# A change to a kernel

A Trainium2 kernel in raw Bass. Each change is traced through the code before it is run; then its result is given, and at the end why.

## The inputs

From the reference program:

~~~python
D_MODEL = 1024
BATCH = 1
SEQ = 256
DEPTH = 2
N_HEADS_A = 8
HEAD_DIM_A = 64
D_A = N_HEADS_A * HEAD_DIM_A
ATTN_PATTERNS = ((128, 1), (512, 4), (2048, 16))
ATTN_BLOCK = 128
NUM_BUCKETS = 32
MAX_DISTANCE = 2048
N_HEADS_M = 4
HEAD_DIM_M = 128
D_M = N_HEADS_M * HEAD_DIM_M
CONV_K = 4
MLSTM_CHUNK = 128
P_IN = 3 * D_A + 2 * D_M
D_FF = 2816
N_EXPERTS = 8
TOP_K = 2
D_FF_E = 3584
N_DENSE = (DEPTH + 1) // 2
N_MOE = DEPTH // 2
ALPHA = (2.0 * DEPTH) ** 0.25
BETA = (8.0 * DEPTH) ** -0.25
LN_EPS = 1e-5
CONV_CH = D_MODEL // 4
CONV_WIDTH = 31
MOBA_HEADS = 4
MOBA_HEAD_DIM = D_MODEL // 16
MOBA_WIDTH = MOBA_HEADS * MOBA_HEAD_DIM
MOBA_BLOCK = 256
MOBA_TOPK = 3
MOBA_Q_CHUNK = 64
GLA_HEADS = 4
GLA_WIDTH = D_MODEL // 2
GLA_DV = GLA_WIDTH // GLA_HEADS
GLA_DK = GLA_DV // 2
GLA_GATE_RANK = 16
GLA_TAU = 16.0
GLA_CHUNK = 32
MIX_WIDTH = CONV_CH + MOBA_WIDTH + GLA_WIDTH
FFN_CONV_WIDTH = 3
NORM_EPS = 1e-6
NEG_INF = -1e30
COL_A = 2 * CONV_CH
COL_B = 3 * MOBA_WIDTH
def setup_inputs(seed=0):
    out = dict(first_inputs(seed))
    for name, value in second_inputs(seed + 1).items():
        if name != "x":
            out[name + "_2"] = value
    return out
def setup_inputs(seed=0):
    import zlib
    import numpy as np
    out = dict(_drawn_inputs(seed))
    spreads = {}
    factors = {'b_gate': 8.0,
     'conv_b': 2.947,
     'm_norm_g': 6.485,
     'router_b': 7.921,
     'conv_b_2': 2.705,
     'conv_ln_b_2': 6.216,
     'gla_gate_b_2': 2.734,
     'ffn_conv_b_2': 3.057}
    for name, (base, spread) in spreads.items():
        noise = np.random.default_rng([zlib.crc32(name.encode()), seed]).standard_normal(out[name].shape)
        drawn = base * np.exp(spread * noise) if base else spread * noise
        out[name] = __import__('jax').numpy.asarray(drawn.astype(out[name].dtype))
    for name, factor in factors.items():
        out[name] = (out[name] * factor).astype(out[name].dtype)
    return out
~~~

## The kernel

This version passes the check below. Parts that the changes do not touch are left out, as marked.

~~~python
from contextlib import ExitStack
import numpy as np
import concourse.bass as bass
from concourse import mybir
ALU = mybir.AluOpType
ACT = mybir.ActivationFunctionType
F32 = mybir.dt.float32
F32R = mybir.dt.float32r
BF16 = mybir.dt.bfloat16
I32 = mybir.dt.int32
AX_X = mybir.AxisListType.X
P = 128
TT = 2
S = TT * P
D = 1024
KC = D // P
HALF = 512
NEG = -1e30
ALPHA = 4.0 ** 0.25
# ... lines 20 to 27 left out
D_FF = 2816
E_N, D_FF_E = 8, 3584
CW = 31
HB, HDB = 4, 64
GH, GDK, GDV = 4, 64, 128
# ... lines 33 to 38 left out
UW = KC * 256
STEP = 3
FFC = 256
MIX1_UNITS = 27
DENSE_STEPS = D_FF // FFC
MOE_STEPS = D_FF_E // FFC
LAYER1_UNITS = MIX1_UNITS + STEP * DENSE_STEPS
EXPERT_UNITS = STEP * MOE_STEPS
MIX2_UNITS = 15
LAYER2_UNITS = MIX2_UNITS + STEP * DENSE_STEPS
MOE_UNIT0 = LAYER1_UNITS + MIX1_UNITS
BLOCK2_UNIT0 = 2 * MIX1_UNITS + STEP * DENSE_STEPS + E_N * EXPERT_UNITS
# ... lines 51 to 63 left out
def constants():
    parts = {}
    def put(name, value):
# ... lines 67 to 95 left out
class Count:
    def __init__(self, const, terms=()):
        self.const, self.terms = const, tuple(terms)
    def __add__(self, n):
        if isinstance(n, Count):
            return Count(self.const + n.const, self.terms + n.terms)
        return Count(self.const + n, self.terms)
    def loop(self, register, step):
        return Count(self.const, self.terms + ((register, step),))
    def value(self, scale=1, plus=0):
        out = self.const * scale + plus
        for register, k in self.terms:
            out = register * (k * scale) + out
        return out
    def turns(self, ring):
        assert all(k % ring == 0 for _, k in self.terms)
        return Count(self.const // ring, [(r, k // ring) for r, k in self.terms])
# ... lines 113 to 120 left out
def spread(ap, axis, n):
    ap = ap.unsqueeze(axis)
    shape = list(ap.shape)
    shape[axis] = n
    return ap.to_broadcast(shape)
def build(nc, A, out):
    ctx = ExitStack()
    with ctx:
        def sb(name, shape, dt=F32, scope=None):
            return (scope or ctx).enter_context(nc.sbuf_tensor(name, shape, dt))
        S_ = Signals(nc, ctx)
# ... lines 132 to 144 left out
        zeros = sb("zeros", [32, HALF], BF16)
        stat = sb("stat", [P, 192])
        norm_gb = sb("norm_gb", [P, 2, D])
        K = {}
        def const_tile(name, group, scope=None):
# ... lines 150 to 156 left out
        ident, ones = K["ident"], K["ones"]
        with ExitStack() as b1:
            cst1 = const_tile("cst1", CONST1, b1)
            bias = sb("bias", [P, HA, S], scope=b1)
            with ExitStack() as m1:
# ... lines 162 to 192 left out
                with ExitStack() as s:
                    ga = sb("ga", [P, TT, FFC], scope=s)
                    gm = sb("gm", [P, TT, FFC], scope=s)
            relb = merged[0:BUCKETS, 0, :].rearrange("p (h m) -> p h m", h=HA)
            relrow = merged[0:BUCKETS, 1, 0:HA]
            with ExitStack() as s:
                sa = sb("sa", [P, 2, HALF], scope=s)
# ... lines 200 to 206 stand in the diff
                rb = sb("rb", [P, E_N], scope=s)
                lg = sb("lg", [P, TT, E_N], scope=s)
                cmp2 = sb("cmp2", [P, 2, E_N, E_N], scope=s)
                rt = sb("rt", [P, 6, TT, E_N], scope=s)
        with ExitStack() as b2:
# ... lines 212 to 246 left out
            with ExitStack() as s:
# ... lines 248 to 251 left out
                h2f = sb("h2f", [P, 2, HALF], scope=s)
                h2_hi = sb("h2_hi", [P, 2, 2, S], F32R, scope=s)
                h2_lo = sb("h2_lo", [P, 2, 2, S], F32R, scope=s)
# ... lines 255 to 261 stand in the diff
        def bank(b, *shape):
            n = int(np.prod(shape))
            v = ps[:, b:b + -(-n // HALF), :].rearrange("p b n -> p (b n)")[:, 0:n]
            if len(shape) == 2:
                v = v.rearrange("p (a b) -> p a b", a=shape[0])
# ... lines 267 to 272 stand in the diff
                slot = u.const % RAW
                sp.wait_ge(S_.lo_ready, u.value(plus=1))
                dst = raw[:, slot, 0:width].rearrange("p (k n) -> p k n", k=src.shape[1])
                sp.dma_start(dst, src).then_inc(raw_landed[slot], 16)
            def columns(w, c0, n):
                return w.rearrange("(k p) n -> p k n", p=P)[:, :, c0:c0 + n]
            def feed_forward(u, w13, w2, steps):
                hidden = steps * FFC
                def val(j):
                    return w13[:, 0:hidden].rearrange("(k p) (j n) -> p k j n", p=P, n=FFC)[:, :, j, :]
                def gat(j):
                    return w13[:, hidden:2 * hidden].rearrange("(k p) (j n) -> p k j n", p=P, n=FFC)[:, :, j, :]
                def down(j):
                    return w2.rearrange("(j c p) n -> p j c n", p=P, c=2)[:, j, :, :]
                load(u, val(0), UW)
                load(u + 1, gat(0), UW)
                pairs = (steps - 1) // 2
                with sp.Fori(0, pairs) as i:
                    for q in range(2):
                        at = (u + (2 + STEP * q)).loop(i, 2 * STEP)
                        load(at, val(i * 2 + (1 + q)), UW)
                        load(at + 1, gat(i * 2 + (1 + q)), UW)
                        load(at + 2, down(i * 2 + q), UW)
                for j in range(2 * pairs + 1, steps):
                    at = u + (2 + STEP * (j - 1))
                    load(at, val(j), UW)
                    load(at + 1, gat(j), UW)
                    load(at + 2, down(j - 1), UW)
                load(u + (STEP * steps - 1), down(steps - 1), UW)
            sp.dma_start(cst[:], A["const0"]).then_inc(S_.start_loaded, 16)
            sp.dma_start(cst1[:], A["const1"]).then_inc(S_.start_loaded, 16)
            sp.dma_start(cst_init[:], A["const3"]).then_inc(S_.start_loaded, 16)
            sp.dma_start(onehot_sb[:], A["onehot"]).then_inc(S_.start_loaded, 16)
            sp.dma_start(relrow, A["rel_bias"]).then_inc(S_.start_loaded, 16)
            sp.dma_start(x[:], A["x"][0].rearrange("(t p) d -> p t d", p=P)).then_inc(S_.start_loaded, 16)
            with sp.Fori(0, 2) as L:
# ... lines 309 to 318 left out
                for n, (c0, w) in enumerate(WO_UNITS):
                    load(u + (22 + n), columns(A["w_o"][L], c0, w), KC * w)
                with sp.If(L == 0):
                    feed_forward(Count(MIX1_UNITS), A["ffn_w13"][0], A["ffn_w2"][0], DENSE_STEPS)
                with sp.Else():
# ... lines 324 to 331 stand in the diff
                for n in range(4):
                    load(u + (11 + n), columns(A["w_out_2"][L], 256 * n, 256), UW)
                feed_forward(u + MIX2_UNITS, A["ffn_w_up_2"][L], A["ffn_w_down_2"][L], DENSE_STEPS)
            sp.wait_ge(S_.result_ready, 1)
            sp.dma_start(out[0].rearrange("(t p) d -> p t d", p=P), xn[:]).then_inc(S_.result_stored, 16)
            sp.wait_ge(S_.result_stored, 16)
        @block.gpsimd
        def _(pool):
# ... lines 340 to 349 left out
            def norm_params(g, b, before):
                pool.wait_ge(S_.xn_ready, before)
                pool.dma_start(norm_gb[:, 0, :], over(g, D)).then_inc(S_.norm_loaded, 16)
                if b is not None:
                    pool.dma_start(norm_gb[:, 1, :], over(b, D)).then_inc(S_.norm_loaded, 16)
            pool.wait_ge(S_.bias_done, 1)
            with pool.Fori(0, 2) as L:
# ... lines 357 to 365 left out
                pool.dma_start(norm_gb[:, 0, :], over(A["ln_g"][L, 0], D)).then_inc(S_.norm_loaded, 16)
                pool.dma_start(norm_gb[:, 1, :], over(A["ln_b"][L, 0], D)).then_inc(S_.norm_loaded, 16)
# ... lines 368 to 404 left out
        def _(pe):
            def unit_parts(u, k, n):
                pe.wait_ge(S_.lo_ready, u.value(plus=RAW + 1))
                slot = u.const % SPL
                return [w[:, slot, 0:k * n].rearrange("p (k n) -> p k n", k=k) for w in (w_hi, w_lo)]
            def product(out, lhs, rhs, first, last):
                pe.matmul(out, lhs[0], rhs[0], start=first, stop=False)
                pe.matmul(out, lhs[0], rhs[1], start=False, stop=False)
                return pe.matmul(out, lhs[1], rhs[0], start=False, stop=last)
# ... lines 414 to 439 left out
            def open_sums():
                for b in range(4):
                    pe.matmul(ps[:, b, :], zeros[:, 0:P], zeros[:], start=True, stop=False)
            def close_sums():
                for b in range(4):
                    m = pe.matmul(ps[:, b, :], zeros[:, 0:P], zeros[:], start=False, stop=True)
                m.then_inc(S_.sums_closed, 1)
            def feed_forward(u, steps, count, hh, hl, sig):
                def up(at, b):
                    project_T(at, b)
                def step_up(j, at, odd, dyn):
                    pe.wait_ge(sig["h_ready"], dyn.value(plus=1))
                    up(at, 4 + 2 * odd)
                    up(at + 1, 5 + 2 * odd)
                def down(at, odd, dyn):
                    pe.wait_ge(sig["h_lo_ready"], dyn.value(plus=1))
                    w = unit_parts(at, 2, D)
                    for c in range(2):
                        for t in range(TT):
                            for h in range(2):
                                m = pe_sum(ps[:, 2 * t + h, :], [v[:, odd, c, t * P:(t + 1) * P] for v in (hh, hl)],
                                           [v[:, c, h * HALF:(h + 1) * HALF] for v in w])
                    m.then_inc(S_.unit_used, 1)
                def pe_sum(o, lhs, rhs):
                    return product(o, lhs, rhs, False, False)
                step_up(0, u, 0, count)
                pairs = (steps - 1) // 2
                with pe.Fori(0, pairs) as i:
                    for q in range(2):
                        at = (u + (2 + STEP * q)).loop(i, 2 * STEP)
                        j = (count + (1 + q)).loop(i, 2)
                        step_up(None, at, (1 + q) % 2, j)
                        down(at + 2, q, j + -1)
                for j in range(2 * pairs + 1, steps):
                    at = u + (2 + STEP * (j - 1))
                    step_up(j, at, j % 2, count + j)
                    down(at + 2, (j - 1) % 2, count + (j - 1))
                down(u + (STEP * steps - 1), (steps - 1) % 2, count + (steps - 1))
# ... lines 478 to 506 left out
            def mixer1(L, u):
# ... lines 508 to 629 left out
                transpose_x(merged, L * 12 + 8)
                for n, (c0, w) in enumerate(WO_UNITS):
                    o = [ps[:, 2 * t + c0 // HALF, c0 % HALF:c0 % HALF + w] for t in range(TT)]
# ... lines 633 to 639 stand in the diff
                    for k in range(KC):
# ... lines 641 to 654 stand in the diff
                def bank_free(n):
                    if n >= 4:
                        pe.wait_ge(S_.proj2_out, L * 11 + (n - 3))
# ... lines 658 to 669 left out
                pe.transpose(ps[:, 7, 162:250], rows2[0:88, 2, :], ident[0:88, 0:88]).then_inc(S_.p2_cols_psum, 1)
# ... lines 671 to 766 left out
            pe.transpose(ps[:, 0, 0:P], ident, ident).then_inc(S_.unit_used, SPL)
            pe.wait_ge(S_.relb_ready, 1)
            for h in range(HA):
                m = pe.matmul(ps[:, h, 0:BUCKET_W], relb[:, h, :], onehot_sb[:], start=True, stop=True)
            m.then_inc(S_.bvec_psum, 1)
            pe.wait_ge(S_.bvec_ready, 1)
# ... lines 773 to 787 stand in the diff
        @block.scalar
        def _(act):
            def split(u, width=UW):
                act.wait_ge(raw_landed[u.const % RAW], u.turns(RAW).value(16, 16))
                act.wait_ge(S_.unit_used, u.value(plus=1))
                act.activation(w_hi[:, u.const % SPL, 0:width], raw[:, u.const % RAW, 0:width], ACT.Copy)\
                   .then_inc(S_.hi_ready, 1)
            def split_next(u):
                for n in range(AHEAD):
                    split(u + n)
            def used(u):
                act.wait_ge(S_.unit_used, u.value(plus=SPL + 1))
            def x_parts(count):
                for b in range(4):
                    act.wait_ge(S_.xT_psum, count + b + 1)
                    act.activation(xT_hi[:, 2 * b:2 * b + 2, :], bank(4 + b, 2, S), ACT.Copy).then_inc(S_.xT_hi_ready, 1)
            def y_parts(src, dst, psum, count, done):
                for b in range(2):
                    act.wait_ge(psum, count + b + 1)
                    act.activation(dst[:, 2 * b:2 * b + 2, :], bank(6 + b, 2, S), ACT.Copy).then_inc(done, 1)
# ... lines 808 to 810 left out
            def feed_forward(u, steps, count, hh, sig, gated):
                def step(j, at, odd, dyn, first):
                    if not first:
                        split(at + 1)
                        split(at + 2)
                    gated(at, odd, dyn)
                    split(at + (2 if first else 3))
                    act.wait_ge(sig["h_ready"], dyn.value(plus=3))
                    act.activation(hh[:, odd], sig["h"][:, odd].rearrange("p (c n) -> p c n", c=2), ACT.Copy)\
                       .then_inc(sig["h_hi_ready"], 1)
                step(0, u, 0, count, True)
                pairs = (steps - 1) // 2
                with act.Fori(0, pairs) as i:
                    for q in range(2):
                        step(None, (u + (2 + STEP * q)).loop(i, 2 * STEP), (1 + q) % 2, (count + (1 + q)).loop(i, 2), False)
                for j in range(2 * pairs + 1, steps):
                    step(j, u + (2 + STEP * (j - 1)), j % 2, count + j, False)
            def silu1(at, odd, dyn):
# ... lines 829 to 839 left out
            def mixer1(L, u):
# ... lines 841 to 886 left out
                act.activation(stat[:, 16:24], stat[:, 16:24], ACT.Ln, bias=1.0).then_inc(S_.f_ln, 1)
# ... lines 888 to 891 left out
                act.activation(stat[:, 80:96], stat[:, 80:96], ACT.Exp).then_inc(S_.dexp_ready, 1)
# ... lines 893 to 909 left out
                for n, (c0, w) in enumerate(WO_UNITS):
                    k = n + AHEAD
                    split(u + (22 + k), KC * WO_UNITS[k][1] if k < len(WO_UNITS) else UW)
                layer_norm_root(L * 3 + 2)
                x_parts(L * 12 + 8)
            def layer_norm_root(count):
                square_root(S_.sqrt_in, S_.sqrt_out, count, stat[:, 120:122])
# ... lines 917 to 925 stand in the diff
                def out(n):
                    split(u + (n + AHEAD))
                    used(u + n)
                out(0)
                act.activation(avT[:, :, CW - 1:], bank(0, 2, S), ACT.Copy).then_inc(S_.proj2_out, 1)
# ... lines 931 to 933 left out
                act.activation(cols2[:], ps[:, 7, 0:250], ACT.Copy).then_inc(S_.p2_cols_ready, 1)
                act.wait_ge(S_.g16_psum, L + 1)
                act.activation(gT[:], ps[0:16, 6, 0:S], ACT.Copy).then_inc(S_.g16_ready, 1)
                out(2)
                act.activation(qbT[:], bank(2, 2, S), ACT.Copy).then_inc(S_.proj2_out, 1)
                out(3)
                act.activation(kbT[:], bank(3, 2, S), ACT.Copy).then_inc(S_.proj2_out, 1)
                out(4)
                act.activation(vb[:], bank(0, TT, 256), ACT.Copy).then_inc(S_.proj2_out, 1)
                out(5)
                act.activation(qcT[:], bank(1, 2, S), ACT.Copy, scale=float(GDK) ** -0.5).then_inc(S_.proj2_out, 1)
                out(6)
                act.activation(kcT[:], bank(2, 2, S), ACT.Copy).then_inc(S_.proj2_out, 1)
                out(7)
                act.activation(vc[:, :, 0:256], bank(3, TT, 256), ACT.Copy).then_inc(S_.proj2_out, 1)
# ... lines 949 to 958 left out
                act.activation(vc[:, :, 256:512], bank(0, TT, 256), ACT.Copy).then_inc(S_.proj2_out, 1)
                out(9)
                act.activation(rT[:, 0:2, :], bank(1, 2, S), ACT.Silu).then_inc(S_.proj2_out, 1)
                out(10)
                act.activation(rT[:, 2:4, :], bank(2, 2, S), ACT.Silu).then_inc(S_.proj2_out, 1)
# ... lines 964 to 970 left out
                for h in range(HB):
# ... lines 972 to 974 left out
                    act.activation(pT2[:, h % 2], bank(6 + h % 2, 3, P), ACT.Copy).then_inc(S_.pT2_ready, 1)
                square_root(S_.sqrt2_in, S_.sqrt2_out, L * 5 + 2, stat[:, 112:120])
                act.wait_ge(S_.yb_psum, L + 1)
                act.activation(yA_hi[:, 2:4, :], bank(6, 2, S), ACT.Copy).then_inc(S_.yT2_hi_ready, 1)
                act.wait_ge(S_.kd_psum, L + 1)
                act.activation(kd[:].rearrange("p t c n -> p (t c n)"), ps[:, 0, :], ACT.Copy).then_inc(S_.kd_ready, 1)
# ... lines 981 to 989 left out
                act.activation(yA_hi[:, 0:2, :], cvT[:], ACT.Copy).then_inc(S_.yT2_hi_ready, 1)
                square_root(S_.sqrt2_in, S_.sqrt2_out, L * 5 + 4, rv[:])
                for q in range(2):
                    act.wait_ge(S_.oc_ready, L * 2 + (q + 1))
                    act.activation(yM_hi[:, 2 * q:2 * q + 2, :], oc[:, 2 * q:2 * q + 2, :], ACT.Copy).then_inc(S_.yT2_hi_ready, 1)
# ... lines 995 to 999 left out
            act.activation(stat[:, 0:1], ones[:, 0:1], ACT.Copy).then_inc(S_.hi_ready, RAW)
            act.wait_ge(S_.bvec_psum, 1)
            act.activation(bvec[:], ps[:, :, 0:BUCKET_W], ACT.Copy).then_inc(S_.bvec_ready, 1)
            for n in range(AHEAD):
                split(Count(n))
            with act.Fori(0, 2) as L:
                mixer1(L, Count(0).loop(L, LAYER1_UNITS))
                with act.If(L == 0):
                    feed_forward(Count(MIX1_UNITS), DENSE_STEPS, Count(0), hT_hi, F1, silu1)
# ... lines 1009 to 1021 stand in the diff
                with act.If(L == 0):
                    split_next(at + STEP * DENSE_STEPS)
                with act.Else():
                    act.nop()
            square_root(S_.sqrt2_in, S_.sqrt2_out, 11, stat[:, 120:122])
        @block.vector
        def _(dve):
            def split(u, width=UW):
                dve.wait_ge(S_.hi_ready, u.value(plus=RAW + 1))
                dve.tensor_tensor(w_lo[:, u.const % SPL, 0:width], raw[:, u.const % RAW, 0:width],
                                  w_hi[:, u.const % SPL, 0:width].bitcast(F32), ALU.subtract).then_inc(S_.lo_ready, 1)
            def split_next(u):
                for n in range(AHEAD):
                    split(u + n)
            def used(u):
                dve.wait_ge(S_.unit_used, u.value(plus=SPL + 1))
# ... lines 1038 to 1043 left out
            def y_parts(dst, hi, ready, count, done):
                for b in range(2):
                    dve.wait_ge(ready, count + b + 1)
                    dve.tensor_tensor(dst[:, 2 * b:2 * b + 2, :], bank(6 + b, 2, S), hi[:, 2 * b:2 * b + 2, :].bitcast(F32),
# ... lines 1048 to 1057 stand in the diff
                dve.drain()
                for t in range(TT):
                    dve.bn_aggr(col(146 + 2 * t, 2), col(122 + 12 * t, 12))
# ... lines 1061 to 1077 left out
            def rms_norm(count, norms, done):
# ... lines 1079 to 1082 left out
                dve.tensor_scalar(col(120, 2), col(120, 2), 1.0 / D, RMS_EPS, ALU.mult, ALU.add).then_inc(S_.sqrt2_in, 1)
# ... lines 1084 to 1090 left out
            def feed_forward(u, steps, count, hh, hl, sig, hidden):
                def step(at, odd, dyn, first):
                    if not first:
                        split(at + 1)
                        split(at + 2)
                    hidden(at, odd, dyn)
                    split(at + (2 if first else 3))
                    dve.wait_ge(sig["h_hi_ready"], dyn.value(plus=1))
                    dve.tensor_tensor(hl[:, odd], sig["h"][:, odd].rearrange("p (c n) -> p c n", c=2),
                                      hh[:, odd].bitcast(F32), ALU.subtract).then_inc(sig["h_lo_ready"], 1)
                step(u, 0, count, True)
                pairs = (steps - 1) // 2
                with dve.Fori(0, pairs) as i:
                    for q in range(2):
                        step((u + (2 + STEP * q)).loop(i, 2 * STEP), (1 + q) % 2, (count + (1 + q)).loop(i, 2), False)
                for j in range(2 * pairs + 1, steps):
                    step(u + (2 + STEP * (j - 1)), j % 2, count + j, False)
            def dense_hidden(at, odd, dyn):
# ... lines 1109 to 1124 stand in the diff
                return dve.tensor_tensor(sc, sc, spread(mx, 2, sc.shape[2]), ALU.subtract)
            def mixer1(L, u):
                dve.memset(xmT[:, :, 0:CONV_K - 1], 0.0)
# ... lines 1128 to 1130 left out
                for tile, heads, b, per, step in ((0, range(0, 8), 4, 4, 1), (1, range(0, 4), 6, 2, 2), (1, range(4, 8), 4, 2, 3)):
                    dve.wait_ge(S_.scores1, L * 3 + step)
# ... lines 1133 to 1158 left out
                for t, sc in enumerate((sc0, sc1)):
                    dve.wait_ge(S_.expd1, L * 2 + t + 1)
                    n = P * (t + 1)
                    dve.tensor_tensor(sc[:], sc[:], spread(K["wincount"][:, S - n:S], 1, HA), ALU.mult).then_inc(S_.prob1, 1)
# ... lines 1163 to 1257 left out
                dve.tensor_scalar(col(112, 8), col(112, 8), 1.0 / HDM, LN_EPS, ALU.mult, ALU.add).then_inc(S_.sqrt_in, 1)
# ... lines 1259 to 1267 left out
                def merge(c):
# ... lines 1269 to 1273 left out
                    dve.tensor_tensor(merged[:, :, c * FFC:(c + 1) * FFC], ga[:], gm[:], ALU.add).then_inc(S_.merged_ready, 1)
                    dve.drain()
                for m_, (kind, c) in enumerate(MERGE_UNITS):
                    split(u + (10 + m_ + AHEAD))
                    if kind in ("ga", "gm"):
                        used(u + (10 + m_))
                        i = kind == "gm"
                        dve.tensor_tensor((ga, gm)[i][:], bank(4 + gates % 4, TT, FFC),
                                          spread(bg[:, int(i), c * FFC:(c + 1) * FFC], 1, TT), ALU.add).then_inc(S_.gate_lin, 1)
# ... lines 1283 to 1287 left out
                    elif c and kind == "m":
                        used(u + (10 + m_))
                        merge(2)
                x_parts(L * 12 + 4)
                for n, (c0, w) in enumerate(WO_UNITS):
# ... lines 1293 to 1298 stand in the diff
                dve.wait_ge(S_.router_loaded, 32)
                dve.tensor_copy(rw_hi[:], rw_raw[:])
                dve.drain()
                dve.tensor_tensor(rw_lo[:], rw_raw[:], rw_hi[:].bitcast(F32), ALU.subtract).then_inc(S_.rw_split, 1)
# ... lines 1303 to 1305 left out
                for t in range(TT):
# ... lines 1307 to 1314 left out
                    dve.reduce_sum(rt[:, 1, t, :], cmp2[:, 0], AX_X)
                    dve.reduce_max(rt[:, 2, t, 0:1], lg[:, t, :], AX_X)
                    dve.drain()
# ... lines 1318 to 1323 stand in the diff
                dve.reduce_sum(col(100, 2), rt[:, 0], AX_X)
                dve.drain()
                dve.reciprocal(col(100, 2), col(100, 2))
# ... lines 1327 to 1338 stand in the diff
                x_parts(L * 8 + 24)
                for n in (0, 1):
                    split(u + (n + AHEAD))
# ... lines 1342 to 1437 left out
                for n in range(NCH - 1):
                    dve.wait_ge(S_.ds_psum, L * (NCH - 1) + (n + 1))
                    for c in range(2):
                        for half in range(2):
                            rows = slice(64 * half, 64 * half + 64)
                            add = bank(3 + n % 2, 2, S)[rows, c, half * GDV:(half + 1) * GDV]
# ... lines 1444 to 1489 left out
            def conv_ffn(L):
                def hidden(at, odd, dyn):
# ... lines 1492 to 1505 left out
                    dve.wait_ge(S_.ua_ready, dyn.value(plus=1))
                    columns(u_a, c_a[:, odd], 0).then_inc(S_.ca_ready, 1)
                    dve.wait_ge(S_.ug_ready, dyn.value(plus=1))
                    columns(u_g, c_g, 22)
                    dve.drain()
                    dve.wait_ge(S_.silu2_ready, dyn.value(plus=1))
# ... lines 1512 to 1515 left out
            dve.memset(stat[:, 1:2], 0.0).then_inc(S_.h1_ready, 2)
            dve.memset(stat[:, 2:3], 0.0).then_inc(S_.h2_ready, 2)
            dve.memset(stat[:, 3:4], 0.0).then_inc(S_.lo_ready, RAW)
            dve.wait_ge(S_.start_loaded, 96)
            dve.tensor_copy(relb, spread(relrow, 2, P)).then_inc(S_.relb_ready, 1)
            dve.wait_ge(S_.bias_loaded, 16 * HA)
            dve.tensor_tensor(bias[:], bias[:], spread(K["winmask"], 1, HA), ALU.add).then_inc(S_.bias_done, 1)
            dve.memset(stat[:, 4:5], 0.0).then_inc(S_.xn_ready, 1)
            for n in range(AHEAD):
                split(Count(n))
            with dve.Fori(0, 2) as L:
                mixer1(L, Count(0).loop(L, LAYER1_UNITS))
# ... lines 1528 to 1544 stand in the diff
                with dve.If(L == 0):
# ... lines 1546 to 1552 stand in the diff
            rms_norm(11, 80, S_.result_ready)
_OUTS = [((1, S, D), "float32")]
def kernel(**inputs):
# ... lines 1556 to 1562 left out
    A = {name: nc.dram_tensor(f"in_{name}", a.shape, mybir.dt.from_np(a.dtype), kind="ExternalInput").ap()
         for name, a in arrays.items()}
# ... lines 1565 to 1568 left out
~~~

## The check

Each version is built for the chip and then run in the instruction-level simulator with its race detector on. The run must end, and the outputs must be finite and agree with the reference within bounds. A version can fail by a data race, a semaphore race, a deadlock, NaN or inf, wrong values, a read of memory that it has not written, or a refusal by the build. The simulator fills memory that was never written with NaN and refuses most reads of bytes that still belong to an earlier tile.

## Change 1, to the kernel above

~~~diff
--- before.py
+++ after.py
@@ -200,7 +200,16 @@
                 hf = sb("hf", [P, 2, HALF], scope=s)
                 hT_hi = sb("hT_hi", [P, 2, 2, S], F32R, scope=s)
                 hT_lo = sb("hT_lo", [P, 2, 2, S], F32R, scope=s)
-                gateb = sb("gateb", [P, E_N, S], scope=s)
+                slot_of = sb("slot_of", [P, TT, 2 * E_N + 1], scope=s)
+                gate_of = sb("gate_of", [P, TT, 2 * E_N + 1], scope=s)
+                pick = sb("pick", [P, TT, P], scope=s)
+                pick_gate = sb("pick_gate", [P, TT, P], scope=s)
+                put = sb("put", [P, TT, P], scope=s)
+                xg_hi = sb("xg_hi", [P, KC, P], F32R, scope=s)
+                xg_lo = sb("xg_lo", [P, KC, P], F32R, scope=s)
+                eo = sb("eo", [P, D], scope=s)
+                y_sum = sb("y_sum", [P, TT, D], scope=s)
+                passes_sb = sb("passes_sb", [1, 1], I32, scope=s)
                 rw_raw = sb("rw_raw", [P, KC, E_N], scope=s)
                 rw_hi = sb("rw_hi", [P, KC, E_N], F32R, scope=s)
                 rw_lo = sb("rw_lo", [P, KC, E_N], F32R, scope=s)
@@ -255,7 +264,6 @@
         ps = ctx.enter_context(nc.psum_tensor("ps", [P, 8, HALF], F32))
         raw_landed = [ctx.enter_context(nc.semaphore(f"raw_landed{i}")) for i in range(RAW)]
         block = ctx.enter_context(nc.Block())
-        gcols = sa[:].rearrange("p b (e t n) -> p b e t n", e=2, t=TT)
         yb, qgT, kgT, kdT, sTm = vb, qcT, laT, cumT, dm
         F1 = {"h": hf, "h_ready": S_.h1_ready, "h_hi_ready": S_.h1_hi_ready, "h_lo_ready": S_.h1_lo_ready}
         F2 = {"h": h2f, "h_ready": S_.h2_ready, "h_hi_ready": S_.h2_hi_ready, "h_lo_ready": S_.h2_lo_ready}
@@ -267,6 +275,8 @@
             if len(shape) == 3:
                 v = v.rearrange("p (a b c) -> p a b c", a=shape[0], b=shape[1])
             return v
+        def block2_units(passes):
+            return Count(MOE_UNIT0, [(passes, E_N * EXPERT_UNITS)])
         @block.sync
         def _(sp):
             def load(u, src, width):
@@ -324,8 +334,16 @@
                     with sp.Fori(0, E_N) as e:
                         feed_forward(Count(MOE_UNIT0).loop(e, EXPERT_UNITS), A["exp_w13"][0][e], A["exp_w2"][0][e],
                                      MOE_STEPS)
+            sp.wait_ge(S_.passes_ready, 1)
+            passes = sp.value_load(passes_sb[0:1, 0:1], min_val=1, max_val=2)
+            with sp.If(passes == 2):
+                with sp.Fori(0, E_N) as e:
+                    feed_forward(Count(MOE_UNIT0 + E_N * EXPERT_UNITS).loop(e, EXPERT_UNITS), A["exp_w13"][0][e],
+                                 A["exp_w2"][0][e], MOE_STEPS)
+            with sp.Else():
+                sp.nop()
             with sp.Fori(0, 2) as L:
-                u = Count(BLOCK2_UNIT0).loop(L, LAYER2_UNITS)
+                u = block2_units(passes).loop(L, LAYER2_UNITS)
                 w_in = A["w_in_2"][L]
                 for n, c0 in enumerate(IN2_COLS):
                     load(u + n, columns(w_in, c0, 256), UW)
@@ -633,7 +651,6 @@
                     project_tok(u + (22 + n), o, x_chunks, w)
                 pe.wait_ge(S_.xn_ready, L * 2 + 2)
                 transpose_x(x, L * 12 + 12)
-                open_sums()
             def router():
                 pe.wait_ge(S_.rw_split, 1)
                 for t in range(TT):
@@ -641,14 +658,85 @@
                         m = product(ps[:, 4, 8 * t:8 * t + 8], [v[:, k, t * P:(t + 1) * P] for v in (xT_hi, xT_lo)],
                                     [v[:, k, :] for v in (rw_hi, rw_lo)], k == 0, k == KC - 1)
                 m.then_inc(S_.logits_psum, 1)
-                for q in range(4):
-                    pe.wait_ge(S_.gcols_ready, q + 1)
-                    for e in range(2):
+                pe.wait_ge(S_.chosen_ready, 1)
+                chosen = rt[:, 1]
+                pe.matmul(ps[:, 5, 0:8], K["before"], chosen[:, 0], start=True, stop=True)
+                pe.matmul(ps[:, 5, 8:16], K["before"], chosen[:, 1], start=True, stop=False)
+                pe.matmul(ps[:, 5, 8:16], ones, chosen[:, 0], start=False, stop=True)
+                pe.matmul(ps[:, 5, 16:24], ones, chosen[:, 0], start=True, stop=False)
+                pe.matmul(ps[:, 5, 16:24], ones, chosen[:, 1], start=False, stop=True).then_inc(S_.slots_psum, 1)
+            def experts(passes):
+                def dispatch(n):
+                    pe.wait_ge(S_.pick_ready, n.value(plus=1))
+                    pe.wait_ge(S_.y_added, n.value(plus=1))
+                    for k in range(KC):
                         for t in range(TT):
-                            m = pe.matmul(ps[:, 4 + q, e * S + t * P:e * S + (t + 1) * P], gcols[:, q % 2, e, t, :], ident,
+                            m = pe.matmul(bank(0, KC, P)[:, k, :], x[:, t, k * P:(k + 1) * P], pick[:, t, :],
+                                          start=t == 0, stop=t == TT - 1)
+                    m.then_inc(S_.xg_psum, 1)
+                def up(at, half):
+                    w = unit_parts(at, KC, FFC)
+                    for k in range(KC):
+                        m = product(ps[:, (6, 2)[half], 0:FFC], [v[:, k, :] for v in (xg_hi, xg_lo)],
+                                    [v[:, k, :] for v in w], k == 0, k == KC - 1)
+                    m.then_inc(S_.unit_used, 1)
+                def hidden_T(n):
+                    pe.wait_ge(S_.he_ready, n.value(plus=1))
+                    for c in range(2):
+                        m = pe.transpose(ps[:, 7, c * P:(c + 1) * P], hf[:, 0, c * P:(c + 1) * P], ident)
+                    m.then_inc(S_.heT_psum, 1)
+                def down(at, n):
+                    pe.wait_ge(S_.heT_lo_ready, n.value(plus=1))
+                    w = unit_parts(at, 2, D)
+                    for c in range(2):
+                        for h in range(2):
+                            m = product(ps[:, 4 + h, :], [v[:, 0, 0, c * P:(c + 1) * P] for v in (hT_hi, hT_lo)],
+                                        [v[:, c, h * HALF:(h + 1) * HALF] for v in w], False, False)
+                    m.then_inc(S_.unit_used, 1)
+                def step(at, n):
+                    pe.wait_ge(S_.silue_ready, n.value(plus=1))
+                    up(at, 0)
+                    hidden_T(n + -1)
+                    up(at + 1, 1)
+                dispatch(Count(0))
+                pe.wait_ge(S_.xg_lo_ready, 1)
+                with pe.Fori(0, passes * E_N) as e:
+                    item = Count(0).loop(e, 1)
+                    u, n = Count(MOE_UNIT0).loop(e, EXPERT_UNITS), Count(0).loop(e, MOE_STEPS)
+                    for t in range(TT):
+                        m = pe.transpose(ps[:, 7, S + t * P:S + (t + 1) * P], pick_gate[:, t, :], ident)
+                    m.then_inc(S_.put_psum, 1)
+                    pe.wait_ge(S_.xg_lo_ready, e + 1)
+                    for h in range(2):
+                        pe.matmul(ps[:, 4 + h, :], zeros[:, 0:P], zeros[:], start=True, stop=False)
+                    pe.wait_ge(S_.silue_ready, n.value(plus=1))
+                    up(u, 0)
+                    pe.wait_ge(S_.y_added, e + 1)
+                    up(u + 1, 1)
+                    pairs = (MOE_STEPS - 1) // 2
+                    with pe.Fori(0, pairs) as i:
+                        for q in range(2):
+                            at = (u + (2 + STEP * q)).loop(i, 2 * STEP)
+                            j = (n + (1 + q)).loop(i, 2)
+                            step(at, j)
+                            down(at + 2, j + -1)
+                    assert 2 * pairs + 2 == MOE_STEPS
+                    at, j = u + (2 + STEP * 2 * pairs), n + (MOE_STEPS - 1)
+                    step(at, j)
+                    dispatch(item + 1)
+                    down(at + 2, j + -1)
+                    hidden_T(j)
+                    down(at + 3, j)
+                    for h in range(2):
+                        m = pe.matmul(ps[:, 4 + h, :], zeros[:, 0:P], zeros[:], start=False, stop=True)
+                    m.then_inc(S_.eo_psum, 1)
+                    pe.wait_ge(S_.eo_ready, e * 2 + 2)
+                    pe.wait_ge(S_.put_ready, e + 1)
+                    for t in range(TT):
+                        for h in range(2):
+                            m = pe.matmul(ps[:, 2 * t + h, :], put[:, t, :], eo[:, h * HALF:(h + 1) * HALF],
                                           start=True, stop=True)
-                    m.then_inc(S_.gateb_psum, 1)
-                pe.wait_ge(S_.gateb_ready, 4)
+                    m.then_inc(S_.y_psum, 1)
             def mixer2(L, u):
                 pe.wait_ge(S_.xn_ready, L * 2 + 6)
                 transpose_x(xn, L * 8 + 28)
@@ -773,15 +861,16 @@
             with pe.Fori(0, 2) as L:
                 mixer1(L, Count(0).loop(L, LAYER1_UNITS))
                 with pe.If(L == 0):
+                    open_sums()
                     feed_forward(Count(MIX1_UNITS), DENSE_STEPS, Count(0), hT_hi, hT_lo, F1)
+                    close_sums()
                 with pe.Else():
                     router()
-                    with pe.Fori(0, E_N) as e:
-                        feed_forward(Count(MOE_UNIT0).loop(e, EXPERT_UNITS), MOE_STEPS,
-                                     Count(DENSE_STEPS).loop(e, MOE_STEPS), hT_hi, hT_lo, F1)
-                close_sums()
+                    pe.wait_ge(S_.passes_ready, 1)
+                    experts(pe.value_load(passes_sb[0:1, 0:1], min_val=1, max_val=2))
+            passes = pe.value_load(passes_sb[0:1, 0:1], min_val=1, max_val=2)
             with pe.Fori(0, 2) as L:
-                u = Count(BLOCK2_UNIT0).loop(L, LAYER2_UNITS)
+                u = block2_units(passes).loop(L, LAYER2_UNITS)
                 mixer2(L, u)
                 feed_forward(u + MIX2_UNITS, DENSE_STEPS, Count(0).loop(L, DENSE_STEPS), h2_hi, h2_lo, F2)
                 close_sums()
@@ -917,9 +1006,42 @@
             def router():
                 act.wait_ge(S_.rexp_in, 1)
                 act.activation(rt[:, 0], rt[:, 0], ACT.Exp).then_inc(S_.rexp_out, 1)
-                for q in range(4):
-                    act.wait_ge(S_.gateb_psum, q + 1)
-                    act.activation(gateb[:, 2 * q:2 * q + 2, :], bank(4 + q, 2, S), ACT.Copy).then_inc(S_.gateb_ready, 1)
+            def experts(passes):
+                def tokens(n):
+                    act.wait_ge(S_.xg_psum, n.value(plus=1))
+                    act.activation(xg_hi[:], bank(0, KC, P), ACT.Copy).then_inc(S_.xg_hi_ready, 1)
+                def silu(at, odd):
+                    used(at)
+                    act.activation(sa[:, odd, 0:FFC], ps[:, 6, 0:FFC], ACT.Silu).then_inc(S_.silue_ready, 1)
+                def hidden_part(n):
+                    act.wait_ge(S_.heT_psum, n.value(plus=1))
+                    act.activation(hT_hi[:, 0, 0, :], ps[:, 7, 0:S], ACT.Copy).then_inc(S_.heT_hi_ready, 1)
+                def step(at, odd, n):
+                    split(at + 1)
+                    split(at + 2)
+                    silu(at, odd)
+                    hidden_part(n + -1)
+                    split(at + 3)
+                act.activation(stat[:, 5:6], ones[:, 0:1], ACT.Copy).then_inc(S_.silue_ready, 1)
+                tokens(Count(0))
+                with act.Fori(0, passes * E_N) as e:
+                    item = Count(0).loop(e, 1)
+                    u, n = Count(MOE_UNIT0).loop(e, EXPERT_UNITS), Count(0).loop(e, MOE_STEPS)
+                    act.wait_ge(S_.put_psum, e + 1)
+                    act.activation(put[:], bank(7, 4, P)[:, 2:4, :], ACT.Copy).then_inc(S_.put_ready, 1)
+                    silu(u, 0)
+                    split(u + 2)
+                    pairs = (MOE_STEPS - 1) // 2
+                    with act.Fori(0, pairs) as i:
+                        for q in range(2):
+                            step((u + (2 + STEP * q)).loop(i, 2 * STEP), (1 + q) % 2, (n + (1 + q)).loop(i, 2))
+                    at, j = u + (2 + STEP * 2 * pairs), n + (MOE_STEPS - 1)
+                    step(at, 1, j)
+                    tokens(item + 1)
+                    hidden_part(j)
+                    split_next(u + EXPERT_UNITS)
+                    act.wait_ge(S_.eo_psum, e + 1)
+                    act.activation(eo[:, 0:HALF], ps[:, 4, :], ACT.Copy).then_inc(S_.eo_ready, 1)
             def mixer2(L, u):
                 square_root(S_.sqrt2_in, S_.sqrt2_out, L * 5 + 1, stat[:, 120:122])
                 x_parts(L * 8 + 24)
@@ -1009,13 +1131,12 @@
                     split_next(Count(LAYER1_UNITS))
                 with act.Else():
                     router()
-                    with act.Fori(0, E_N) as e:
-                        at = Count(MOE_UNIT0).loop(e, EXPERT_UNITS)
-                        feed_forward(at, MOE_STEPS, Count(DENSE_STEPS).loop(e, MOE_STEPS), hT_hi, F1, silu1)
-                        split_next(at + EXPERT_UNITS)
+                    act.wait_ge(S_.passes_ready, 1)
+                    experts(act.value_load(passes_sb[0:1, 0:1], min_val=1, max_val=2))
                 square_root(S_.sqrt_in, S_.sqrt_out, L * 3 + 3, stat[:, 120:122])
+            passes = act.value_load(passes_sb[0:1, 0:1], min_val=1, max_val=2)
             with act.Fori(0, 2) as L:
-                u = Count(BLOCK2_UNIT0).loop(L, LAYER2_UNITS)
+                u = block2_units(passes).loop(L, LAYER2_UNITS)
                 mixer2(L, u)
                 at = u + MIX2_UNITS
                 feed_forward(at, DENSE_STEPS, Count(0).loop(L, DENSE_STEPS), h2_hi, F2, conv2)
@@ -1048,10 +1169,11 @@
                                       ALU.subtract).then_inc(done, 1)
             def col(a, n=1):
                 return stat[:, a:a + n]
+            def add_to_x():
+                for t in range(TT):
+                    dve.scalar_tensor_tensor(x[:, t, :], x[:, t, :], ALPHA, bank(2 * t, D), ALU.mult, ALU.add)
+                dve.drain()
             def layer_norm(count, norms):
-                for t in range(TT):
-                    dve.scalar_tensor_tensor(x[:, t, :], x[:, t, :], ALPHA, bank(2 * t, D), ALU.mult, ALU.add)
-                dve.drain()
                 for t in range(TT):
                     for h in range(2):
                         dve.bn_stats(col(122 + 12 * t + 6 * h, 6), x[:, t, h * HALF:(h + 1) * HALF])
@@ -1109,16 +1231,6 @@
                 dve.wait_ge(S_.silu1_ready, dyn.value(plus=1))
                 used(at + 1)
                 dve.tensor_tensor(hf[:, odd], sa[:, odd], ps[:, 5 + 2 * odd, :], ALU.mult).then_inc(S_.h1_ready, 1)
-            def expert_hidden(e):
-                def hidden(at, odd, dyn):
-                    dve.wait_ge(S_.silu1_ready, dyn.value(plus=1))
-                    used(at + 1)
-                    dve.tensor_tensor(hf[:, odd], sa[:, odd], ps[:, 5 + 2 * odd, :], ALU.mult)
-                    dve.drain()
-                    h = hf[:, odd].rearrange("p (c n) -> p c n", c=2)
-                    g = gateb[:, bass.ds(e, 1), :].rearrange("p o n -> p (o n)")
-                    dve.tensor_tensor(h, h, spread(g, 1, 2), ALU.mult).then_inc(S_.h1_ready, 1)
-                return hidden
             def less_max(sc, mx):
                 dve.reduce_max(mx, sc, AX_X)
                 dve.drain()
@@ -1293,6 +1405,7 @@
                     k = n + AHEAD
                     split(u + (22 + k), KC * WO_UNITS[k][1] if k < len(WO_UNITS) else UW)
                 used(u + (MIX1_UNITS - 1))
+                add_to_x()
                 layer_norm(L * 3 + 2, L * 64 + 32)
                 x_parts(L * 12 + 8)
             def router():
@@ -1318,6 +1431,7 @@
                     dve.tensor_scalar(rt[:, 1, t, :], rt[:, 1, t, :], 2.0, None, ALU.is_lt)
                     m = dve.tensor_scalar(rt[:, 0, t, :], lg[:, t, :], rt[:, 2, t, 0:1], None, ALU.subtract)
                 m.then_inc(S_.rexp_in, 1)
+                dve.memset(stat[:, 6:7], 0.0).then_inc(S_.chosen_ready, 1)
                 dve.wait_ge(S_.rexp_out, 1)
                 dve.tensor_tensor(rt[:, 0], rt[:, 0], rt[:, 1], ALU.mult)
                 dve.drain()
@@ -1327,12 +1441,74 @@
                 dve.drain()
                 dve.tensor_tensor(rt[:, 0], rt[:, 0], spread(col(100, 2), 2, E_N), ALU.mult)
                 dve.drain()
-                for q in range(4):
-                    if q >= 2:
-                        dve.wait_ge(S_.gateb_psum, q - 1)
-                    for e in range(2):
-                        m = dve.tensor_copy(gcols[:, q % 2, e], spread(rt[:, 0, :, 2 * q + e], 2, P))
-                    m.then_inc(S_.gcols_ready, 1)
+                for b in range(2):
+                    dve.tensor_copy(gate_of[:, :, b * E_N:(b + 1) * E_N], rt[:, 0])
+                dve.wait_ge(S_.slots_psum, 1)
+                dve.tensor_tensor(rt[:, 3], rt[:, 1], bank(5, TT, E_N), ALU.mult)
+                dve.tensor_scalar(rt[:, 4], rt[:, 1], 4.0 * S, -4.0 * S, ALU.mult, ALU.add)
+                dve.reduce_max(col(102), ps[:, 5, 16:24], AX_X)
+                dve.drain()
+                dve.tensor_tensor(slot_of[:, :, 0:E_N], rt[:, 3], rt[:, 4], ALU.add)
+                dve.tensor_scalar(passes_sb[:], stat[0:1, 102:103], float(P), 1.0, ALU.is_gt, ALU.add).then_inc(S_.passes_ready, 1)
+                dve.drain()
+                dve.tensor_scalar(slot_of[:, :, E_N:2 * E_N], slot_of[:, :, 0:E_N], float(P), None, ALU.subtract)
+                dve.memset(slot_of[:, :, 2 * E_N:], -1.0)
+                dve.memset(gate_of[:, :, 2 * E_N:], 0.0)
+                dve.tensor_scalar(y_sum[:], x[:], ALPHA, None, ALU.mult).then_inc(S_.y_added, 1)
+                dve.drain()
+            def experts(passes):
+                def tokens_of(n):
+                    at = n.value()
+                    for t in range(TT):
+                        s = slot_of[:, t, bass.ds(at, 1)]
+                        dve.tensor_scalar(pick[:, t, :], K["iota"], s, None, ALU.is_equal)
+                        m = dve.tensor_scalar(pick_gate[:, t, :], K["iota"], s, gate_of[:, t, bass.ds(at, 1)],
+                                              ALU.is_equal, ALU.mult)
+                    m.then_inc(S_.pick_ready, 1)
+                def tokens(n):
+                    dve.wait_ge(S_.xg_hi_ready, n.value(plus=1))
+                    dve.tensor_tensor(xg_lo[:], bank(0, KC, P), xg_hi[:].bitcast(F32), ALU.subtract).then_inc(S_.xg_lo_ready, 1)
+                def hidden(at, odd):
+                    used(at + 1)
+                    dve.tensor_tensor(hf[:, 0, 0:FFC], sa[:, odd, 0:FFC], ps[:, 2, 0:FFC], ALU.mult).then_inc(S_.he_ready, 1)
+                def hidden_part(n):
+                    dve.wait_ge(S_.heT_hi_ready, n.value(plus=1))
+                    dve.tensor_tensor(hT_lo[:, 0, 0, :], ps[:, 7, 0:S], hT_hi[:, 0, 0, :].bitcast(F32), ALU.subtract)\
+                       .then_inc(S_.heT_lo_ready, 1)
+                def step(at, odd, n):
+                    split(at + 1)
+                    split(at + 2)
+                    hidden_part(n + -1)
+                    split(at + 3)
+                    dve.wait_ge(S_.silue_ready, n.value(plus=2))
+                    hidden(at, odd)
+                tokens_of(Count(0))
+                tokens(Count(0))
+                with dve.Fori(0, passes * E_N) as e:
+                    item = Count(0).loop(e, 1)
+                    u, n = Count(MOE_UNIT0).loop(e, EXPERT_UNITS), Count(0).loop(e, MOE_STEPS)
+                    split(u + 2)
+                    dve.wait_ge(S_.silue_ready, n.value(plus=2))
+                    hidden(u, 0)
+                    dve.wait_ge(S_.put_psum, e + 1)
+                    tokens_of(item + 1)
+                    pairs = (MOE_STEPS - 1) // 2
+                    with dve.Fori(0, pairs) as i:
+                        for q in range(2):
+                            step((u + (2 + STEP * q)).loop(i, 2 * STEP), (1 + q) % 2, (n + (1 + q)).loop(i, 2))
+                    at, j = u + (2 + STEP * 2 * pairs), n + (MOE_STEPS - 1)
+                    step(at, 1, j)
+                    tokens(item + 1)
+                    hidden_part(j)
+                    split_next(u + EXPERT_UNITS)
+                    dve.wait_ge(S_.eo_psum, e + 1)
+                    dve.tensor_copy(eo[:, HALF:], ps[:, 5, :]).then_inc(S_.eo_ready, 1)
+                    dve.wait_ge(S_.y_psum, e + 1)
+                    dve.tensor_tensor(y_sum[:].rearrange("p t n -> p (t n)"), y_sum[:].rearrange("p t n -> p (t n)"),
+                                      bank(0, TT * D), ALU.add).then_inc(S_.y_added, 1)
+                dve.drain()
+                dve.tensor_copy(x[:], y_sum[:])
+                dve.drain()
             def mixer2(L, u):
                 rms_norm(L * 5 + 1, L * 32 + 16, S_.xn_ready)
                 dve.memset(avT[:, :, 0:CW - 1], 0.0)
@@ -1528,17 +1704,16 @@
                 with dve.If(L == 0):
                     feed_forward(Count(MIX1_UNITS), DENSE_STEPS, Count(0), hT_hi, hT_lo, F1, dense_hidden)
                     split_next(Count(LAYER1_UNITS))
+                    dve.wait_ge(S_.sums_closed, 1)
+                    add_to_x()
                 with dve.Else():
                     router()
-                    with dve.Fori(0, E_N) as e:
-                        at = Count(MOE_UNIT0).loop(e, EXPERT_UNITS)
-                        feed_forward(at, MOE_STEPS, Count(DENSE_STEPS).loop(e, MOE_STEPS), hT_hi, hT_lo, F1, expert_hidden(e))
-                        split_next(at + EXPERT_UNITS)
-                dve.wait_ge(S_.sums_closed, L + 1)
+                    experts(dve.value_load(passes_sb[0:1, 0:1], min_val=1, max_val=2))
                 layer_norm(L * 3 + 3, L * 64 + 64)
             dve.wait_ge(S_.const2_loaded, 16)
+            passes = dve.value_load(passes_sb[0:1, 0:1], min_val=1, max_val=2)
             with dve.Fori(0, 2) as L:
-                u = Count(BLOCK2_UNIT0).loop(L, LAYER2_UNITS)
+                u = block2_units(passes).loop(L, LAYER2_UNITS)
                 mixer2(L, u)
                 at = u + MIX2_UNITS
                 feed_forward(at, DENSE_STEPS, Count(0).loop(L, DENSE_STEPS), h2_hi, h2_lo, F2, conv_ffn(L))
@@ -1546,7 +1721,7 @@
                     split_next(at + STEP * DENSE_STEPS)
                 with dve.Else():
                     dve.nop()
-                dve.wait_ge(S_.sums_closed, L + 3)
+                dve.wait_ge(S_.sums_closed, L + 2)
                 for t in range(TT):
                     dve.tensor_tensor(x[:, t, :], x[:, t, :], bank(2 * t, D), ALU.add)
                 dve.drain()
~~~

### Trace

1. The hunks, in order.
 - Allocation: `gateb` goes; `slot_of`, `gate_of`, `pick`, `pick_gate`, `put`, `xg_hi`, `xg_lo`, `eo`, `y_sum`, `passes_sb` arrive; alias `gcols` goes.
 - `block2_units(passes)`: unit base with a register term of 336 units.
 - SP: `passes_ready` wait, `value_load`, optional second set of expert loads.
 - PE: `open_sums` moves; `router` computes slots in bank 5; new `experts` uses banks 0-7 and `pick_ready`, `y_added`, `xg_psum`, `he_ready`, `heT_psum`, `put_psum`, `eo_psum`, `y_psum`.
 - ACT: new `experts` (`xg_hi_ready`, `silue_ready`, `heT_hi_ready`, `put_ready`, `eo_ready`).
 - DVE: `add_to_x` split out, `expert_hidden` removed, router writes slots and `passes_sb`, new `experts`, `sums_closed` counts changed.

2. Unit counts. `EXPERT_UNITS` = 3 * 14 = 42, so a pass is 336 units; `LAYER1_UNITS` = 27 + 33 = 60, `LAYER2_UNITS` = 48. Does a register term of 336 upset `turns`? 336 is a multiple of 42, and the passing code already loops units by 42, so any ring dividing 42 divides 336. With one pass `block2_units` gives MOE_UNIT0 + 336, which equals BLOCK2_UNIT0 (54 + 33 + 336 = 423 against 87 + 336 = 423). The counts agree.

3. `sums_closed`. The expert branch no longer calls `close_sums`, so layer 0 gives 1 and block 2 gives 2 and 3. The new DVE waits are `sums_closed, 1` and then `L + 2`, that is 2 and 3. These match.

4. Who writes `passes_sb` before the reads? DVE's `tensor_scalar(passes_sb[:], ... ALU.is_gt, ALU.add).then_inc(S_.passes_ready, 1)`. SP, PE and ACT each wait for `passes_ready` 1 before their first `value_load`. DVE has no wait, but three `dve.drain()` calls follow or surround it before `experts(dve.value_load(...))`, the last one closing the router. Each later load stands after an earlier ordered one on the same queue.

5. Router slots. PE waits `chosen_ready` 1, which DVE raises on a memset issued after the `rt[:, 1]` writes; the Trainium skill says VectorE's queue is strict FIFO. In bank 5 three groups open one after another: columns 0:8 are complete before 8:16 starts, and 8:16 before 16:24. The PSUM page says a first matmul clears written-bits and not data, so finished columns keep their values. DVE reads bank 5 only after `slots_psum` 1.

6. First dispatch, n = 0. `pe.wait_ge(S_.pick_ready, n.value(plus=1))` asks for 1: `tokens_of(Count(0))` raises it to 1. `pe.wait_ge(S_.y_added, n.value(plus=1))` asks for 1: the router's `dve.tensor_scalar(y_sum[:], x[:], ALPHA, ...).then_inc(S_.y_added, 1)` gives 1. Banks 0 and 1 are written, `xg_psum` = 1, ACT makes `xg_hi`, DVE makes `xg_lo`, and `xg_lo_ready` = 1. PE passes and enters the loop.

7. Loop start, e = 0. PE transposes `pick_gate` into bank 7 columns 256:512 and raises `put_psum` to 1. `silue_ready` is 1 from ACT's `stat[:, 5:6]` copy, so `up(u, 0)` runs on bank 6. `y_added` ≥ e + 1 = 1 holds, so `up(u + 1, 1)` runs on bank 2. ACT copies `put`, then `silu(u, 0)` raises `silue_ready` to 2; DVE waits n + 2 = 2, multiplies into `hf` and raises `he_ready` to 1. DVE then waits `put_psum` 1 and runs `tokens_of(item + 1)`: `pick_ready` = 2.

8. A middle step, j = 1. PE waits `silue_ready` 2, runs `up(at, 0)`, then `hidden_T(0)` waits `he_ready` 1, so DVE has left bank 2 before `up(at + 1, 1)` rewrites it. Could `hidden_T` write bank 7 while ACT still copies `put` from it? `he_ready` 1 follows `silue_ready` 2, which ACT raises after the `put` copy; that chain orders them. ACT's `hidden_part(0)` takes `heT_psum` 1, DVE's takes `heT_hi_ready` 1, and `down` waits `heT_lo_ready` 1. `hT_hi` is rewritten for step 1 only after `hidden_T(1)`, which PE issues behind `down(…, 0)`; the TensorE page states matmuls complete in program order. The pipeline advances to j = 13.

9. End of trip e = 0 on PE: `step(at, j)`, then `dispatch(item + 1)`. Here `item = Count(0).loop(e, 1)`, so `item + 1` has const 1 and term (e, 1). `n.value(plus=1)` is 1 + 1 + e = 2. `pick_ready` ≥ 2 holds from step 7. The other wait asks for `y_added` ≥ 2. What is its value?

10. The printed increments of `y_added` are two: the router's, giving 1, and the loop's last DVE line, `dve.tensor_tensor(y_sum..., bank(0, TT * D), ALU.add).then_inc(S_.y_added, 1)`. That line stands behind `dve.wait_ge(S_.y_psum, e + 1)`, for e = 0 a wait for 1. `y_psum` is raised by `m.then_inc(S_.y_psum, 1)` on PE, after `down(at + 2, …)`, `hidden_T(j)`, `down(at + 3, j)`, `eo_psum` and the `put` matmuls, all of them behind `dispatch(item + 1)` in PE's program. Sequencer waits hold the queue behind them, so PE never reaches them.

11. Could another engine free it? ACT goes from `step(at, 1, j)` into `tokens(item + 1)`, waiting `xg_psum` ≥ 2, which only that dispatch raises. DVE waits in `tokens(item + 1)` for `xg_hi_ready` 2, which comes from ACT. SP only loads weights. `y_added` is a name this change introduces, with its increments in the printed hunks, and no engine outside DVE raises it there. The cycle is PE (`y_added` 2) → DVE (`xg_hi_ready` 2) → ACT (`xg_psum` 2) → PE. Even with DVE past that point it would need `y_psum` 1 from PE.

12. Is the count itself read properly? The companion wait `pe.wait_ge(S_.y_added, e + 1)` in the same trip asks for 1 at e = 0, consistent with 1 initial count plus e sums. The dispatch asks one more than any sum finished by then, so every trip would stall and the first does.

13. Remaining places, briefly. All new PSUM operands belong to PE, ACT and DVE, which may touch PSUM; the `y_sum` add has one PSUM input. Final `x` copy follows the last dispatch through `xg_hi_ready`. Where names such as `K["before"]` and the signal list are made is left out; the verdict does not rest on them.

14. Forecast: no earlier race was found up to trip 0's end, and the stall in steps 9 to 11 occurs on every schedule, whether passes is 1 or 2. The run is expected to stop with PE waiting on `y_added` 2.

Verdict before the run: it deadlocks (chance of passing: 3 in 100).

### Result

The version deadlocked.

~~~text
DeadlockException: Deadlock detected!
simulate(): machine quiescent with 42 timeline(s) still parked — deadlock:
  core 0 I-1027: parked on SemWait { wait: SyncWait { sync_type: semaphore, id: 121, ant_name: Some("xn_ready"), wait_mode: sem_ge_imm, wait_value: Some(5), wait_reg: None }, receive_overhead_ns: 8 }
  core 0 I-3553: parked on SemWait { wait: SyncWait { sync_type: semaphore, id: 174, ant_name: Some("y_added"), wait_mode: sem_ge_reg, wait_value: None, wait_reg: Some("PE_tmp_3549") }, receive_overhead_ns: 29 }
  core 0 I-5738: parked on SemWait { wait: SyncWait { sync_type: semaphore, id: 175, ant_name: Some("xg_psum"), wait_mode: sem_ge_reg, wait_value: None, wait_reg: Some("Activation_tmp_5735") }, receive_overhead_ns: 8 }
[cut]
~~~

## Trying a fix

Steps 9 to 11 found this fault: the PE line parked on `y_added` is `dispatch(item + 1)`, and Activation parked on `xg_psum` is `tokens(item + 1)`. Banks 0 and 1 need only trip e - 1's sum, so item n must ask for n, not n + 1.

~~~diff
--- before.py
+++ after.py
@@ -669,5 +669,5 @@
                 def dispatch(n):
                     pe.wait_ge(S_.pick_ready, n.value(plus=1))
-                    pe.wait_ge(S_.y_added, n.value(plus=1))
+                    pe.wait_ge(S_.y_added, n.value())
                     for k in range(KC):
                         for t in range(TT):
~~~

In trip e the dispatch now asks for e + 1, which the router's increment and the e finished sums supply. The first dispatch asks for 0, but `pick_ready` already follows the router's `y_added` on DVE. The later `y` matmuls reuse banks 0 and 1 after `heT_lo_ready`, behind both token copies. The end of a trip, the extra dispatch of the last item and block 2 have not run yet, so a hidden fault remains possible. Chance of passing: 82 in 100.

The patched version passed the check.

The run confirms that the dispatch passes and that the trips it took end with correct values in the simulator; it does not show whether these were one pass or two, and it was not run on a chip. The patch cures the fault. The cause's "must ask for n" is too strong: PE has already passed `pe.wait_ge(S_.y_added, e + 1)` in the same trip, and for the first item `pick_ready` follows the router's increment, so the mended wait adds no order.

## Why change 1 failed

The deciding rule comes from the code: a wait cannot be met by an increment that stands behind it, directly or through another engine's wait. Before the change the experts' sums stayed in banks 0 to 3 until `close_sums`, so no trip needed a sum to be added before the next could begin.

A chip would hang too, since the Trainium skill's page on debugging hangs lists an unsatisfiable set of semaphore waits as a cause.

The trace in hindsight. The trace's forecast was right. Steps 9 to 11 decided it, and they hold; the message confirms the PE and ACT ends of the cycle.

Step 2 holds without the left-out value of `RAW`: the `turns` assertion held in code that already loops by 42, and 336 is a multiple of 42. Step 13 names `K["before"]` and the signal list as left out. The patched version, which differs by one line, settles that doubt for the simulator. The trace named no second fault, and the run showed none.

To carry over. When work for the next loop trip is issued ahead, evaluate each wait inside the shared helper with that next index, and check that its count can be reached by increments that do not stand behind the same wait, directly or through another engine's wait.
